# Rebalancing the low-part weight split between GpSimd and VectorE in the expert loop

A Trainium2 kernel in raw Bass, reviewed for correctness before it was run.

## The reference

~~~python
import jax, jax.numpy as jnp
from jax import lax
import numpy as np
D_MODEL = 1024
BATCH = 1
SEQ = 512
DEPTH = 1
GRID_W = 64
D_CONV = 512
CONV_K = 31
NA_HEADS = 8
NA_HEAD_DIM = 64
D_NA = NA_HEADS * NA_HEAD_DIM
D_IN = 2 * D_CONV + 3 * D_NA
D_MIX = D_CONV + D_NA
WIN_H = 8
WIN_W = 16
QB = WIN_W
KBW = 2 * WIN_W
N_COL_BLOCKS = GRID_W // QB
N_EXPERTS = 32
TOP_K = 4
D_FF = D_MODEL
SWIGLU_LIMIT = 7.0
SWIGLU_ALPHA = 1.702
MOE_BLOCK = 128
EPS = 1e-5
kernel_name = "hybrid_conformer_conv_natten2d_moe_encoder"
def rmsnorm(x, g):
    xf = x.astype(jnp.float32)
    y = xf * lax.rsqrt(jnp.mean(xf * xf, axis=-1, keepdims=True) + EPS) * g.astype(jnp.float32)
    return y.astype(x.dtype)
def conformer_conv(a, g, conv_w, conv_b, ln_g, ln_b):
    u = a * jax.nn.sigmoid(g)
    u = lax.conv_general_dilated(
        u, conv_w[:, None, :].astype(u.dtype), window_strides=(1,),
        padding=[(CONV_K // 2, CONV_K // 2)],
        dimension_numbers=("NWC", "WIO", "NWC"),
        feature_group_count=D_CONV) + conv_b
    uf = u.astype(jnp.float32)
    mu = jnp.mean(uf, axis=-1, keepdims=True)
    var = jnp.mean(jnp.square(uf - mu), axis=-1, keepdims=True)
    un = (uf - mu) * lax.rsqrt(var + EPS) * ln_g.astype(jnp.float32) + ln_b.astype(jnp.float32)
    return jax.nn.silu(un).astype(a.dtype)
def neighbourhood_attention(q, k, v, rpb):
    B, S, H, Dh = q.shape
    rows = S // GRID_W
    kh = min(WIN_H, rows)
    scale = Dh ** -0.5
    qg = q.reshape(B, rows, N_COL_BLOCKS, QB, H, Dh)
    kg = k.reshape(B, rows, GRID_W, H, Dh)
    vg = v.reshape(B, rows, GRID_W, H, Dh)
    col = jnp.arange(GRID_W, dtype=jnp.int32).reshape(N_COL_BLOCKS, QB)
    c0 = jnp.clip(col - WIN_W // 2, 0, GRID_W - WIN_W)
    blk_start = jnp.clip(jnp.arange(N_COL_BLOCKS, dtype=jnp.int32) * QB - WIN_W // 2, 0, GRID_W - KBW)
    key_col = blk_start[:, None] + jnp.arange(KBW, dtype=jnp.int32)[None, :]
    col_valid = (key_col[:, None, :] >= c0[:, :, None]) & (key_col[:, None, :] < c0[:, :, None] + WIN_W)
    dcol_idx = jnp.clip(key_col[:, None, :] - col[:, :, None], -(WIN_W - 1), WIN_W - 1) + (WIN_W - 1)
    valid = col_valid[None, :, None, :, None, :]
    def row_fn(args):
        i, q_row = args
        r0 = jnp.clip(i - kh // 2, 0, rows - kh)
        k_slab = lax.dynamic_slice_in_dim(kg, r0, kh, axis=1)
        v_slab = lax.dynamic_slice_in_dim(vg, r0, kh, axis=1)
        k_blk = k_slab[:, :, key_col]
        v_blk = v_slab[:, :, key_col]
        s = jnp.einsum("bnqhd,brnkhd->bnhqrk", q_row, k_blk,
                       preferred_element_type=jnp.float32) * scale
        drow_idx = r0 + jnp.arange(kh, dtype=jnp.int32) - i + (WIN_H - 1)
        bias = rpb[:, drow_idx[None, None, :, None], dcol_idx[:, :, None, :]]
        s = s + jnp.moveaxis(bias, 0, 1)[None].astype(jnp.float32)
        s = jnp.where(valid, s, jnp.float32(-1e30))
        p = jax.nn.softmax(s.reshape(B, N_COL_BLOCKS, H, QB, kh * KBW), axis=-1)
        p = p.reshape(B, N_COL_BLOCKS, H, QB, kh, KBW).astype(v.dtype)
        return jnp.einsum("bnhqrk,brnkhd->bnqhd", p, v_blk)
    out = lax.map(row_fn, (jnp.arange(rows, dtype=jnp.int32), jnp.moveaxis(qg, 1, 0)))
    return jnp.moveaxis(out, 0, 1).reshape(B, S, H * Dh)
def mixer(xn, w_in, b_in, conv_w, conv_b, ln_g, ln_b, rpb, w_out, b_out):
    B, S, _ = xn.shape
    proj = jnp.einsum("bsd,de->bse", xn, w_in) + b_in
    glu_a, glu_g, q, k, v = jnp.split(
        proj, [D_CONV, 2 * D_CONV, 2 * D_CONV + D_NA, 2 * D_CONV + 2 * D_NA], axis=-1)
    conv_out = conformer_conv(glu_a, glu_g, conv_w, conv_b, ln_g, ln_b)
    na_out = neighbourhood_attention(q.reshape(B, S, NA_HEADS, NA_HEAD_DIM),
                                     k.reshape(B, S, NA_HEADS, NA_HEAD_DIM),
                                     v.reshape(B, S, NA_HEADS, NA_HEAD_DIM), rpb)
    mixed = jnp.concatenate([conv_out, na_out], axis=-1)
    return jnp.einsum("bse,ed->bsd", mixed, w_out) + b_out
def moe(xn, w_router, b_router, w_gate, b_gate, w_up, b_up, w_down, b_down):
    B, S, D = xn.shape
    T = B * S
    xt = xn.reshape(T, D)
    logits = (xt @ w_router + b_router).astype(jnp.float32)
    top_vals, top_idx = lax.top_k(logits, TOP_K)
    gates = jax.nn.softmax(top_vals, axis=-1)
    tk = T * TOP_K
    exp_flat = top_idx.reshape(tk)
    tok_flat = jnp.arange(tk, dtype=jnp.int32) // TOP_K
    gate_flat = gates.reshape(tk)
    order = jnp.argsort(exp_flat)
    s_exp, s_tok, s_gate = exp_flat[order], tok_flat[order], gate_flat[order]
    sizes = jnp.bincount(exp_flat, length=N_EXPERTS).astype(jnp.int32)
    offsets = jnp.cumsum(sizes) - sizes
    padded = (sizes + MOE_BLOCK - 1) // MOE_BLOCK * MOE_BLOCK
    pad_ends = jnp.cumsum(padded)
    pad_offsets = pad_ends - padded
    dest = pad_offsets[s_exp] + jnp.arange(tk, dtype=jnp.int32) - offsets[s_exp]
    cap = tk + N_EXPERTS * MOE_BLOCK
    n_blocks = cap // MOE_BLOCK
    tok_pad = jnp.zeros((cap,), jnp.int32).at[dest].set(s_tok)
    gate_pad = jnp.zeros((cap,), jnp.float32).at[dest].set(s_gate)
    blk_exp = jnp.minimum(
        jnp.searchsorted(pad_ends, jnp.arange(n_blocks, dtype=jnp.int32) * MOE_BLOCK, side="right"),
        N_EXPERTS - 1).astype(jnp.int32)
    x_blocks = xt[tok_pad].reshape(n_blocks, MOE_BLOCK, D)
    def expert_block(args):
        xb, e = args
        gt = jnp.minimum(xb @ w_gate[e] + b_gate[e], SWIGLU_LIMIT)
        up = jnp.clip(xb @ w_up[e] + b_up[e], -SWIGLU_LIMIT, SWIGLU_LIMIT)
        hdn = (up + 1.0) * (gt * jax.nn.sigmoid(SWIGLU_ALPHA * gt))
        return hdn @ w_down[e] + b_down[e]
    y = lax.map(expert_block, (x_blocks, blk_exp)).reshape(cap, D)
    y = y * gate_pad[:, None].astype(y.dtype)
    out = jax.ops.segment_sum(y, tok_pad, num_segments=T)
    return out.reshape(B, S, D)
def setup_inputs(seed: int = 0) -> dict:
    key = jax.random.key(seed)
    ks = jax.random.split(key, 22)
    def nrm(k, shape, scale):
        return jax.random.normal(k, shape, jnp.float32) * scale
    return {
        "x": nrm(ks[0], (BATCH, SEQ, D_MODEL), 1.0),
        "g_mix": 1.0 + nrm(ks[1], (DEPTH, D_MODEL), 0.02),
        "w_in": nrm(ks[2], (DEPTH, D_MODEL, D_IN), D_MODEL ** -0.5),
        "b_in": nrm(ks[3], (DEPTH, D_IN), 0.01),
        "conv_w": nrm(ks[4], (DEPTH, CONV_K, D_CONV), CONV_K ** -0.5),
        "conv_b": nrm(ks[5], (DEPTH, D_CONV), 0.01),
        "ln_g": 1.0 + nrm(ks[6], (DEPTH, D_CONV), 0.02),
        "ln_b": nrm(ks[7], (DEPTH, D_CONV), 0.01),
        "rpb": nrm(ks[8], (DEPTH, NA_HEADS, 2 * WIN_H - 1, 2 * WIN_W - 1), 0.02),
        "w_out": nrm(ks[9], (DEPTH, D_MIX, D_MODEL), D_MIX ** -0.5),
        "b_out": nrm(ks[10], (DEPTH, D_MODEL), 0.01),
        "g_ffn": 1.0 + nrm(ks[11], (DEPTH, D_MODEL), 0.02),
        "w_router": nrm(ks[12], (DEPTH, D_MODEL, N_EXPERTS), D_MODEL ** -0.5),
        "b_router": nrm(ks[13], (DEPTH, N_EXPERTS), 0.01),
        "w_gate": nrm(ks[14], (DEPTH, N_EXPERTS, D_MODEL, D_FF), D_MODEL ** -0.5),
        "b_gate": nrm(ks[15], (DEPTH, N_EXPERTS, D_FF), 0.01),
        "w_up": nrm(ks[16], (DEPTH, N_EXPERTS, D_MODEL, D_FF), D_MODEL ** -0.5),
        "b_up": nrm(ks[17], (DEPTH, N_EXPERTS, D_FF), 0.01),
        "w_down": nrm(ks[18], (DEPTH, N_EXPERTS, D_FF, D_MODEL), D_FF ** -0.5),
        "b_down": nrm(ks[19], (DEPTH, N_EXPERTS, D_MODEL), 0.01),
        "g_final": 1.0 + nrm(ks[20], (D_MODEL,), 0.02),
    }
def reference(x, g_mix, w_in, b_in, conv_w, conv_b, ln_g, ln_b, rpb, w_out, b_out,
              g_ffn, w_router, b_router, w_gate, b_gate, w_up, b_up, w_down, b_down, g_final):
    h = x
    for l in range(DEPTH):
        xn = rmsnorm(h, g_mix[l])
        h = h + mixer(xn, w_in[l], b_in[l], conv_w[l], conv_b[l], ln_g[l], ln_b[l],
                      rpb[l], w_out[l], b_out[l])
        xn = rmsnorm(h, g_ffn[l])
        h = h + moe(xn, w_router[l], b_router[l], w_gate[l], b_gate[l], w_up[l], b_up[l],
                    w_down[l], b_down[l])
    return rmsnorm(h, g_final)
_drawn_inputs = setup_inputs
def setup_inputs(seed=0):
    import zlib
    import numpy as np
    out = dict(_drawn_inputs(seed))
    spreads = {}
    factors = {'ln_b': 4.794,
     'rpb': 4.608,
     'b_gate': 8.0,
     'b_up': 8.0,
     'b_down': 8.0,
     'g_final': 8.702,
     'b_in': 2.667}
    for name, (base, spread) in spreads.items():
        noise = np.random.default_rng([zlib.crc32(name.encode()), seed]).standard_normal(out[name].shape)
        drawn = base * np.exp(spread * noise) if base else spread * noise
        out[name] = __import__('jax').numpy.asarray(drawn.astype(out[name].dtype))
    for name, factor in factors.items():
        out[name] = (out[name] * factor).astype(out[name].dtype)
    return out
~~~

## The kernel before

This version passed the check below.

Parts that the change does not touch are left out, as marked.

~~~python
import numpy as np
import concourse.bass as bass
from concourse import mybir
from contextlib import ExitStack
F32 = mybir.dt.float32
DBG=[]
F32R = mybir.dt.float32r
BF16 = mybir.dt.bfloat16
I32 = mybir.dt.int32
U32 = mybir.dt.uint32
ALU = mybir.AluOpType
ACT = mybir.ActivationFunctionType
AX = mybir.AxisListType
P = 128
SEQ, D_MODEL = 512, 1024
GRID_W, N_ROWS = 64, 8
QB = 16
NQ = GRID_W // QB
D_CONV, CONV_K = 512, 31
PAD = CONV_K // 2
HEADS, HEAD_DIM = 8, 64
WIN_H, WIN_W = 8, 16
N_EXPERTS, TOP_K, D_FF = 32, 4, 1024
EPS = 1e-5
SWIGLU_LIMIT, SWIGLU_ALPHA = 7.0, 1.702
NEG = 1e30
KD = D_MODEL // P
CC = D_CONV // P
HALF = D_MODEL // 2
RPB_H, RPB_W = 2 * WIN_H - 1, 2 * WIN_W - 1
RPB_PITCH = 64
RUN = WIN_H * RPB_PITCH
CAP = 112
EXTRA = (SEQ - 1) // CAP
MAX_OVERFLOW = (SEQ * TOP_K - 1) // CAP
N_BLOCKS = N_EXPERTS + MAX_OVERFLOW
COLS = N_BLOCKS + 2 - N_BLOCKS % 2
NJ = NQ * TOP_K
UNITS = 7
PIECES, PIECE = 12, 2048
RAW_RING, SPLIT_RING = 6, 4
AHEAD = SPLIT_RING - 1
POOL_PIECES = (5, 11)
DVE_PIECES = [i for i in range(PIECES) if i not in POOL_PIECES]
def encoder_kernel(nc, x, g_mix, w_in, b_in, conv_w, conv_b, ln_g, ln_b, rpb, w_out, b_out,
                   g_ffn, w_router, b_router, w_gate, b_gate, w_up, b_up, w_down, b_down,
                   g_final, out):
    ctx = ExitStack()
    with ctx:
        def sb(name, shape, dt=F32):
            return ctx.enter_context(nc.sbuf_tensor(name, shape, dt))
        def sem(name):
            return ctx.enter_context(nc.semaphore(name))
        rpb_pad = nc.dram_tensor("rpb_pad", [QB, HEADS * RPB_H + 1, RPB_PITCH], F32, kind="Internal").ap()
        xn2_rows = nc.dram_tensor("xn2_rows", [SEQ, D_MODEL], F32, kind="Internal").ap()
        y_rows = nc.dram_tensor("y_rows", [N_BLOCKS * CAP, D_MODEL], F32, kind="Internal").ap()
        free = [-(-nc.sbuf_base // 64) * 64]
        def area(name, shape, dt=F32):
            at = free[0]
            align = 32
            size = int(np.prod(shape[1:])) * (2 if dt == BF16 else 4)
            free[0] = at + -(-size // align) * align
            DBG.append((name, at, size))
            return nc.alloc_sbuf_tensor_at(name, shape, dt, offset=at), at
        def sb(name, shape, dt=F32):
            return area(name, shape, dt)[0]
        def over(name, at, word, shape, dt=F32R):
            return nc.alloc_sbuf_tensor_at(name, shape, dt, offset=at + 4 * word)
        h = sb("h", [P, NQ, D_MODEL])
        ring, ring_at = area("ring", [P, UNITS, KD * HALF])
        area_a, a_at = area("area_a", [P, 4096])
        area_q, q_at = area("area_q", [P, 2048])
        area_k, k_at = area("area_k", [P, 2048])
        area_v, v_at = area("area_v", [P, 2048])
        area_u, u_at = area("area_u", [P, CC * (SEQ + 2 * PAD)])
        area_m, m_at = area("area_m", [P, 4096])
        area_t, t_at = area("area_t", [P, HEADS * 384])
        w_high = over("w_high", ring_at, 0, [P, SPLIT_RING, PIECE])
        w_raw = over("w_raw", ring_at, 2 * 4096, [P, RAW_RING, PIECE], F32)
        w_low = over("w_low", ring_at, 5 * 4096, [P, SPLIT_RING, PIECE])
        bias_gu = over("bias_gu", a_at, 0, [P, D_MODEL])
        bias_d = over("bias_d", a_at, 1024, [P, D_MODEL])
        xT_high = over("xT_high", k_at, 0, [P, KD, CAP])
        xT_low = over("xT_low", k_at, 1024, [P, KD, CAP])
        hT_high = over("hT_high", m_at, 2048, [P, KD, CAP])
        hT_low = over("hT_low", m_at, 3072, [P, KD, CAP])
        pos_1h = over("pos_1h", t_at, 0, [P, NJ, CAP])
        blk_1h = over("blk_1h", t_at, NJ * CAP, [P, NJ, COLS])
        iota_i = over("iota_i", m_at, 1024, [P, 384], I32)
        iota_u = area_m[:, 1408:1792]
        before = area_m[:, 1792:1920]
        def unit(s):
            return ring[:, s, :].rearrange("p (k f) -> p k f", k=KD)
        xnT = area_a[:, :].rearrange("p (k t) -> p k t", k=KD)
        qT = area_q[:, :].rearrange("p (k t) -> p k t", k=4)
        kT = area_k[:, :].rearrange("p (k t) -> p k t", k=4)
        v_sb = area_v[:, :].rearrange("p (n f) -> p n f", n=NQ)
        u_pad = area_u[:, :].rearrange("p (c t) -> p c t", c=CC)
        mixedT = area_m[:, :].rearrange("p (k t) -> p k t", k=KD)
        xn_tile = area_q[:, :].rearrange("p (b d) -> p b d", b=2)
        gmix_row = area_k[:, 0:1024]
        bout_row = area_k[:, 1024:2048]
        zeros = ring[:, 6, 0:D_MODEL]
        sg = area_v[:, 0:1024].rearrange("p (b t) -> p b t", b=2)
        stage = area_m[:, 0:1024].rearrange("p (s q) -> p s q", s=8)
        raw_bias = area_m[:, 2048:3072].rearrange("p (b t) -> p b t", b=2)
        mask = area_m[:, 3072:3072 + 896]
        sq = area_u[:, 0:1024].rearrange("p (b t) -> p b t", b=2)
        ln_rs = area_u[:, 1024:1536]
        silu_sig = area_u[:, 1536:2048]
        convT_out = [area_u[:, 0:512], area_u[:, 512:1024], area_u[:, 1024:1536], area_a[:, 3584:4096]]
        T_mid = area_t[:, :].rearrange("p (h t) -> p h t", h=HEADS)
        T_edge = ring[:, 0, :].rearrange("p (h e t) -> p h e t", h=HEADS, e=2)
        S_sb = area_a[:, 0:1152].rearrange("p (b t) -> p b t", b=3)
        P_sb = area_a[:, 1152:2304].rearrange("p (b t) -> p b t", b=3)
        PT_sb = area_a[:, 2304:3072].rearrange("p (b t) -> p b t", b=2)
        O_sb = area_a[:, 3072:3584]
        wr = area_t[:, 2048:2304].rearrange("p (k e) -> p k e", k=KD)
        br_row = area_t[:, 2304:2336]
        xn2 = area_a[:, :].rearrange("p (n d) -> p n d", n=NQ)
        xn2T = [a[:, :].rearrange("p (b k t) -> p b k t", b=2, k=KD) for a in (area_q, area_k)]
        gffn_row = area_v[:, 0:1024]
        gfin_row = area_v[:, 1024:2048]
        xg = area_m[:, 0:1024]
        y_sb = area_m[:, 1024:2048]
        bias_stage = area_v[:, 0:1024]
        g_lim = area_t[0:CAP, 0:1024].rearrange("p (b f) -> p b f", b=2)
        g_silu = area_t[0:CAP, 1024:2048].rearrange("p (b f) -> p b f", b=2)
        u_lim = area_q[0:CAP, 0:1024].rearrange("p (b f) -> p b f", b=2)
        h_tok = area_q[0:CAP, 1024:2048].rearrange("p (b f) -> p b f", b=2)
        exp_1h = area_u[:, 0:512].rearrange("p (i e) -> p i e", i=NJ)
        picked = area_u[:, 512:1024].rearrange("p (i e) -> p i e", i=NJ)
        cmp = area_u[:, 1024:1024 + MAX_OVERFLOW * N_EXPERTS]
        junk_norm = [area_t[:, 0:1024], area_t[:, 1024:2048]]
        junk = area_t[:, 0:1024]
        y_tok = ring[:, :, :].rearrange("p s f -> p (s f)").rearrange("p (i d) -> p i d", d=D_MODEL)
        rpb_tile = area_t[0:HEADS * RPB_H + 1, 2048:2048 + RPB_PITCH]
        neg_max, row_max, row_sum = (area_u[:, 2048 + 32 * i:2080 + 32 * i] for i in range(3))
        late_at = NJ * (CAP + COLS)
        top_val = area_t[:, late_at:late_at + 32].rearrange("p (n j) -> p n j", n=NQ)
        top_idx = over("top_idx", t_at, late_at + 32, [P, NQ, 8], U32)
        chosen = over("chosen", t_at, late_at + 64, [P, NQ, N_EXPERTS], BF16)
        tok_tab = over("tok_tab", t_at, late_at + 128, [CAP, COLS], I32)
        gates = area_t[:, late_at + 128 + COLS:late_at + 144 + COLS].rearrange("p (n j) -> p n j", n=NQ)
        gate_neg, gate_sum = (area_t[:, late_at + 144 + COLS + NQ * i:late_at + 148 + COLS + NQ * i] for i in range(2))
        first_slot, pos_i, slot = (over(name, t_at, 2048 + NJ * i, [P, NJ], I32)
                                   for i, name in enumerate(("first_slot", "pos_i", "slot")))
        ovf_exp = over("ovf_exp", t_at, 2048 + 3 * NJ, [1, MAX_OVERFLOW], I32)
        e_idx, rank, first_j, extra_j, is_extra, blk, pos, tmp_j = (area_q[:, NJ * i:NJ * (i + 1)] for i in range(8))
        counts, n_extra, first_extra, ovf_exp_f = (area_q[:, 128 + 32 * i:160 + 32 * i] for i in range(4))
        ovf_exp_f = ovf_exp_f[0:1, 0:MAX_OVERFLOW]
        cum = area_q[:, 256:256 + 4 * N_EXPERTS].rearrange("p (b e) -> p b e", b=2)
        ident = sb("ident", [P, P])
        mean_w, mean_at = area("mean_w", [P, P])
        selector = over("selector", mean_at, 0, [P, CAP])
        is_expert = sb("is_expert", [P, N_EXPERTS])
        ones_b = sb("ones_b", [P, P], BF16)
        before_b = sb("before_b", [P, P], BF16)
        colT = sb("colT", [P, 32])
        convT = sb("convT", [P, P])
        logits = convT[:, :].rearrange("p (n e) -> p n e", n=NQ)
        bq = sb("bq", [P, 4])
        p_int = sb("p_int", [P, 3], I32)
        c_flt = sb("c_flt", [P, 2])
        win_lo = sb("win_lo", [P, 3])
        win_hi = sb("win_hi", [P, 3])
        iota_f = sb("iota_f", [P, 128])
        thresholds = sb("thresholds", [P, EXTRA])
        tok_id = sb("tok_id", [P, NQ])
        minus_half = sb("minus_half", [P, 1])
        eps_col = sb("eps_col", [P, 1])
        ss = sb("ss", [P, 3 * NQ])
        ms = sb("ms", [P, 3 * NQ])
        rstd = sb("rstd", [P, 3 * NQ])
        row_inv = sb("row_inv", [P, 32])
        tok_now = sb("tok_now", [CAP, 1], I32)
        n_ovf = sb("n_ovf", [1, 1], I32)
        bank = [ctx.enter_context(nc.psum_tensor(f"bank{i}", [P, 512], F32)) for i in range(8)]
        x_loaded = [sem(f"x_loaded{n}") for n in range(NQ)]
        win_loaded = [sem(f"win_loaded{i}") for i in range(5)]
        wout_loaded = sem("wout_loaded")
        raw_piece = [sem(f"raw_piece{i}") for i in range(RAW_RING)]
        rows_loaded = sem("rows_loaded")
        bout_loaded = sem("bout_loaded")
        stage_loaded = sem("stage_loaded")
        router_loaded = sem("router_loaded")
        norm_rows_loaded = sem("norm_rows_loaded")
        rpb_tile_loaded = sem("rpb_tile_loaded")
        rpb_stored = sem("rpb_stored")
        raw_loaded = sem("raw_loaded")
        consts_ready = sem("consts_ready")
        iotas_ready = sem("iotas_ready")
        upad_zeroed = sem("upad_zeroed")
        rpb_zeroed = sem("rpb_zeroed")
        mask_step = sem("mask_step")
        ss_ready = sem("ss_ready")
        ms_ready = sem("ms_ready")
        rstd_ready = sem("rstd_ready")
# ... lines 199 to 295 left out
        def wait_low(eng, b, i):
            if i in POOL_PIECES:
                eng.wait_ge(low_pool, len(POOL_PIECES) * b + POOL_PIECES.index(i) + 1)
            else:
                eng.wait_ge(low_dve, len(DVE_PIECES) * b + DVE_PIECES.index(i) + 1)
        def keys_of(n):
            return max(n - 1, 0), min(n + 2, NQ)
        def table_of(n, hd):
            if n == 0:
                return T_edge[:, hd, 0, :]
            if n == NQ - 1:
                return T_edge[:, hd, 1, :]
            return T_mid[:, hd, :]
        steps = [(n, hd) for n in range(NQ) for hd in range(HEADS)]
        NS = len(steps)
        block = ctx.enter_context(nc.Block())
        @block.sync
        def _(sp):
            for n in range(NQ):
                sp.dma_start(h[:, n, :], x_blocks[n]).then_inc(x_loaded[n], 16)
            for i, col in enumerate((1, 0, 2, 3, 4)):
                sp.dma_start(unit(1 + i), win_v[:, :, col * HALF:(col + 1) * HALF]).then_inc(win_loaded[i], 16)
            sp.wait_ge(rpb_tile_loaded, 16)
            for c in range(QB):
                sp.dma_start(rpb_pad[c], rpb_tile[:, :]).then_inc(rpb_stored, 16)
            sp.wait_ge(rpb_stored, 16 * QB)
            copy_size = (HEADS * RPB_H + 1) * RPB_PITCH
            for pair in range(HEADS // 2):
                if pair:
                    sp.wait_ge(tables_ready, 6 * pair)
                for r in range(N_ROWS):
                    start = (2 * pair * RPB_H + WIN_H - 1 - r) * RPB_PITCH + QB - 1
                    src = bass.AP(rpb_pad.tensor, rpb_pad.offset + start,
                                  [[copy_size - 1, QB], [RPB_H * RPB_PITCH, 2], [1, RUN]])
                    sp.dma_start(raw_bias[r * QB:(r + 1) * QB, :, :], src).then_inc(raw_loaded, 16)
            spare = y_rows[N_EXPERTS * CAP:, :].rearrange("(p i) (j f) -> p (i j) f", p=CAP, f=D_MODEL)
            sp.wait_ge(zeros_ready, 1)
            sp.dma_start(spare, zeros[0:CAP].unsqueeze(1).to_broadcast([CAP, spare.shape[1], spare.shape[2]])).then_inc(y_stored, 16)
            sp.wait_ge(y_stored, 16)
            sp.dma_start(unit(6), wout_v[:, :, 0:HALF]).then_inc(wout_loaded, 16)
            sp.wait_ge(proj_done, 8)
            sp.dma_start(unit(1), wout_v[:, :, HALF:]).then_inc(wout_loaded, 16)
            def load(i, e):
                src = piece_src(i, e)
                dst = w_raw[:, i % RAW_RING, :].rearrange("p (k f) -> p k f", f=src.shape[2])
                sp.dma_start(dst, src).then_inc(raw_piece[i % RAW_RING], 16)
            for i in range(2):
                load(i, 0)
            for g, i in ((12, 2), (16, 4)):
                sp.wait_ge(proj_done, g)
                load(i, 0)
                load(i + 1, 0)
            for i in range(RAW_RING, PIECES):
                wait_low(sp, 0, i - RAW_RING)
                load(i, 0)
            def weights(b, e):
                for i in range(PIECES):
                    if i < RAW_RING:
                        wait_low(sp, b - 1, i + RAW_RING)
                    else:
                        wait_low(sp, b, i - RAW_RING)
                    load(i, e)
            with sp.Fori(1, N_EXPERTS) as b:
                weights(b, b)
            sp.wait_ge(overflow_ready, 2)
            trips = sp.value_load(n_ovf[0:1, 0:1], min_val=0, max_val=MAX_OVERFLOW)
            with sp.If(trips > 0):
                with sp.Fori(N_EXPERTS, trips + N_EXPERTS) as b:
                    e = sp.value_load(ovf_exp[0:1, bass.ds(b - N_EXPERTS, 1)], min_val=0, max_val=N_EXPERTS - 1)
                    weights(b, e)
            for n in range(NQ):
                sp.wait_ge(final_ready, n + 1)
                sp.dma_start(out_blocks[n], y_tok[:, n * TOP_K, :]).then_inc(out_stored, 16)
            sp.wait_ge(out_stored, 16 * NQ)
        @block.gpsimd
        def _(pool):
            g = nc.gpsimd
            g.memset(minus_half[:, :], -0.5).then_inc(consts_ready, 1)
            g.memset(ident[:, :], 0.0).then_inc(consts_ready, 1)
            g.memset(ones_b[:, :], 1.0).then_inc(consts_ready, 1)
            g.memset(before, 1.0).then_inc(consts_ready, 1)
            g.memset(mean_w[:, :], 1.0 / D_CONV).then_inc(consts_ready, 1)
            g.memset(eps_col[:, :], EPS).then_inc(consts_ready, 1)
            pool.wait_ge(consts_ready, 6)
            g.affine_select(out=ident[:, :], in_=ident[:, :], compare_op=ALU.not_equal, fill=1.0,
                            base=0, pattern=[[-1, P]], channel_multiplier=1).then_inc(consts_ready, 1)
            g.affine_select(out=before, in_=before, compare_op=ALU.is_gt, fill=0.0,
                            base=0, pattern=[[1, P]], channel_multiplier=-1).then_inc(consts_ready, 1)
            g.memset(zeros, 0.0).then_inc(zeros_ready, 1)
            g.memset(rpb_tile[:, :], 0.0).then_inc(rpb_zeroed, 1)
            g.iota(iota_i[:, :], [[QB, 3], [0, N_ROWS], [1, QB]], base=0, channel_multiplier=0).then_inc(iotas_ready, 1)
            pool.wait_ge(consts_ready, 8)
            g.tensor_copy(before_b[:, :], before).then_inc(consts_ready, 1)
            g.iota(p_int[:, 0:1], [[0, 1]], base=0, channel_multiplier=1).then_inc(iotas_ready, 1)
            g.iota(iota_f[:, :], [[1, 128]], base=0, channel_multiplier=0,
                   allow_small_or_imprecise_dtypes=True).then_inc(iotas_ready, 1)
            g.iota(tok_id[:, :], [[P, NQ]], base=0, channel_multiplier=1,
                   allow_small_or_imprecise_dtypes=True).then_inc(iotas_ready, 1)
            g.iota(thresholds[:, :], [[CAP, EXTRA]], base=CAP, channel_multiplier=0,
                   allow_small_or_imprecise_dtypes=True).then_inc(iotas_ready, 1)
            g.memset(area_u[:, :], 0.0).then_inc(upad_zeroed, 1)
            pool.wait_ge(rpb_zeroed, 1)
            pool.dma_start(rpb_tile[0:HEADS * RPB_H, QB:QB + RPB_W],
                           rpb[0].rearrange("h a b -> (h a) b")).then_inc(rpb_tile_loaded, 16)
            def rstd_of(i, ready):
                g.tensor_scalar(ms[:, i:i + 1], ss[:, i:i + 1], 1.0 / D_MODEL, EPS, ALU.mult, ALU.add).then_inc(ms_ready, 1)
                pool.wait_ge(ms_ready, i + 1)
                g.tensor_tensor(rstd[:, i:i + 1], ms[:, i:i + 1], minus_half[:, :], ALU.pow).then_inc(rstd_ready, 1)
            for n in range(NQ):
                pool.wait_ge(ss_ready, n + 1)
                rstd_of(n, ss_ready)
            pool.wait_ge(bout_loaded, 16)
            for n in range(NQ):
                pool.wait_ge(xn_ready, n + 1)
                g.tensor_tensor(h[:, n, :], h[:, n, :], bout_row, ALU.add).then_inc(xb_ready, 1)
            pool.wait_ge(mask_step, 13)
            for hd in range(HEADS):
                pool.wait_ge(raw_loaded, 16 * N_ROWS * (hd // 2 + 1))
                raw = raw_bias[:, hd % 2, :].rearrange("p (r w) -> p r w", r=N_ROWS)
                for kind, (dst, m0, m1, o) in enumerate(((T_mid[:, hd, :], 0, 3, 0), (T_edge[:, hd, 0, :], 1, 3, 384),
                                                         (T_edge[:, hd, 1, :], 0, 2, 640))):
                    w = (m1 - m0) * P
                    src = raw[:, :, m0 * QB:m1 * QB].rearrange("p r (m c) -> p m r c", c=QB)
                    g.tensor_tensor(dst.rearrange("p (m r c) -> p m r c", r=N_ROWS, c=QB), src,
                                    mask[:, o:o + w].rearrange("p (m r c) -> p m r c", r=N_ROWS, c=QB),
                                    ALU.add).then_inc(tables_ready, 1)
            for c in range(CC):
                pool.wait_ge(ln_rs_ready, 1)
                g.tensor_tensor(mixedT[:, c, :], mixedT[:, c, :], ln_rs, ALU.mult).then_inc(ln_scaled, 1)
            for c in range(CC):
                pool.wait_ge(silu_sig_ready, c + 1)
                g.tensor_scalar(mixedT[:, c, :], mixedT[:, c, :], colT[:, 24 + c:25 + c], colT[:, 28 + c:29 + c],
                                ALU.mult, ALU.add).then_inc(ln_affine, 1)
                pool.wait_ge(ln_affine, c + 1)
                natural = [a.rearrange("p (r n q) -> p n r q", n=NQ, q=QB) for a in (mixedT[:, c, :], silu_sig)]
                g.tensor_tensor(convT_out[c].rearrange("p (n r q) -> p n r q", n=NQ, q=QB), *natural, ALU.mult).then_inc(silu_ready, 1)
            for n in range(NQ):
                pool.wait_ge(ss2_ready, n + 1)
                rstd_of(NQ + n, ss2_ready)
            def gather(b):
                g.tensor_copy(tok_now[:, :], tok_tab[:, bass.ds(b, 1)])
                pool.drain()
                g.indirect_dma_start(out=xg[0:CAP, :], out_offset=None, in_=xn2_rows,
                                     in_offset=bass.IndirectOffsetOnAxis(ap=tok_now[:, 0:1], axis=0)).then_inc(xg_loaded, 16)
            pool.wait_ge(table_ready, 1)
            pool.wait_ge(xn2_stored, 16 * NQ)
            pool.wait_ge(wout_done, 2 * NQ)
            gather(0)
            def select(e):
                g.tensor_copy(selector[:, :], is_expert[:, bass.ds(e, 1)].to_broadcast([P, CAP])).then_inc(selector_ready, 1)
            def low_part(b, i):
                pool.wait_ge(high_ready, PIECES * b + i + 1)
                g.tensor_tensor(w_low[:, i % SPLIT_RING, :], w_raw[:, i % RAW_RING, :],
                                w_high[:, i % SPLIT_RING, :].bitcast(F32), ALU.subtract).then_inc(low_pool, 1)
            def silu(b, half):
                pool.wait_ge(g_sig_ready, 2 * b + half + 1)
                g.tensor_tensor(g_silu[:, half], g_lim[:, half], g_silu[:, half], ALU.mult).then_inc(g_silu_ready, 1)
            def pool_block(b, next_e=None):
                pool.wait_ge(xg_loaded, 16 * (b + 1))
                pool.wait_ge(xg_transposed, b + 1)
                gather(b + 1)
                silu(b, 0)
                low_part(b, 5)
                silu(b, 1)
                low_part(b, 11)
                if next_e is not None:
                    pool.wait_ge(piece_used, PIECES * b + 9)
                    select(next_e)
            select(0)
            pool_block(0, 1)
            with pool.Fori(1, N_EXPERTS - 1) as b:
                pool_block(b, b + 1)
            pool_block(N_EXPERTS - 1)
            pool.wait_ge(overflow_ready, 2)
            trips = pool.value_load(n_ovf[0:1, 0:1], min_val=0, max_val=MAX_OVERFLOW)
            with pool.If(trips > 0):
                with pool.Fori(N_EXPERTS, trips + N_EXPERTS) as b:
                    e = pool.value_load(ovf_exp[0:1, bass.ds(b - N_EXPERTS, 1)], min_val=0, max_val=N_EXPERTS - 1)
                    pool.wait_ge(piece_used, PIECES * b)
                    select(e)
                    pool_block(b)
            pool.wait_ge(slot_ready, 1)
            pool.wait_ge(y_stored, 16 * (trips + N_EXPERTS + 1))
            g.tensor_tensor(slot[:, :], first_slot[:, :], pos_i[:, :], ALU.add).then_inc(slot_ready, 1)
            pool.wait_ge(slot_ready, 2)
            for i in range(NJ):
                g.indirect_dma_start(out=y_tok[:, i, :], out_offset=None, in_=y_rows,
                                     in_offset=bass.IndirectOffsetOnAxis(ap=slot[:, i:i + 1], axis=0)).then_inc(y_back[i // TOP_K], 16)
            for n in range(NQ):
                pool.wait_ge(ss3_ready, n + 1)
                rstd_of(2 * NQ + n, ss3_ready)
        @block.scalar
        def _(act):
            s = nc.scalar
            act.dma_start(gmix_row, row_bcast(g_mix, D_MODEL)).then_inc(rows_loaded, 16)
            act.dma_start(stage[0:20, 0, :], b_in[0].rearrange("(c p) -> c p", p=P)).then_inc(stage_loaded, 16)
            for i, vec in enumerate((conv_b, ln_g, ln_b)):
                act.dma_start(stage[20 + CC * i:20 + CC * (i + 1), 0, :],
                              vec[0].rearrange("(c p) -> c p", p=P)).then_inc(stage_loaded, 16)
            act.dma_start(stage[0:CONV_K * CC, 1, :],
                          conv_w[0].rearrange("k (c p) -> (k c) p", p=P)).then_inc(stage_loaded, 16)
            act.dma_start(bout_row, row_bcast(b_out, D_MODEL)).then_inc(bout_loaded, 16)
            def xnT_half(n):
                act.wait_ge(xn_transposed, 2 * n + 2)
                s.copy(xnT[:, 4:8, n * P:(n + 1) * P],
                       bank[4 + (2 * n + 1) % 4][:, :].rearrange("p (k t) -> p k t", k=4)).then_inc(xnT_act, 1)
            def pT_out(j):
                m0, m1 = keys_of(steps[j][0])
                w = (m1 - m0) * P
                act.wait_ge(p_transposed, j + 1)
                s.copy(PT_sb[:, 1, 0:w], bank[6][:, 0:w]).then_inc(pT_act, 1)
            for n in range(NQ):
                act.wait_ge(x_loaded[n], 16)
                if n:
                    act.wait_ge(ss_ready, n)
                s.activation(junk_norm[n % 2], h[:, n, :], ACT.Square, accum_out=ss[:, n:n + 1]).then_inc(ss_ready, 1)
            for n in range(NQ):
                xnT_half(n)
            act.wait_ge(cols_ready, 1)
            for c in range(CC):
                act.wait_ge(proj_done, 2 * c + 1)
                if c >= 2:
                    act.wait_ge(glu_ready, 4 * (c - 1))
                s.activation(sg[:, c % 2, :], bank[2 * c % 4][:, :], ACT.Sigmoid, bias=colT[:, 4 + c:5 + c]).then_inc(act_evac, 1)
            act.wait_ge(bq_ready, 1)
            for i in range(4):
                act.wait_ge(proj_done, 8 + i + 1)
                s.activation(qT[:, i, :], bank[i][:, :], ACT.Identity, bias=bq[:, i:i + 1], scale=HEAD_DIM ** -0.5).then_inc(act_evac, 1)
            act.wait_ge(xb_ready, NQ)
            for i in range(4):
                act.wait_ge(proj_done, 12 + i + 1)
                s.activation(kT[:, i, :], bank[i][:, :], ACT.Identity, bias=colT[:, 12 + i:13 + i]).then_inc(act_evac, 1)
            act.wait_ge(glu_ready, 16)
            for n in range(NQ):
                act.wait_ge(proj_done, 16 + n + 1)
                s.copy(v_sb[:, n, :], bank[n][:, :]).then_inc(act_evac, 1)
            for c in range(CC):
                act.wait_ge(centred, c + 1)
                if c >= 2:
                    act.wait_ge(var_part, c - 1)
                s.activation(sq[:, c % 2, :], mixedT[:, c, :], ACT.Square).then_inc(squared, 1)
            act.wait_ge(var_part, CC)
            s.activation(ln_rs, bank[5][:, :], ACT.Sqrt, bias=eps_col[:, :]).then_inc(std_ready, 1)
            for i in range(NS):
                n, hd = steps[i]
                m0, m1 = keys_of(n)
                w = (m1 - m0) * P
                act.wait_ge(neg_max_ready, i + 1)
                if i >= 3:
                    act.wait_ge(p_transposed, i - 2)
                s.activation(P_sb[:, i % 3, 0:w], S_sb[:, i % 3, 0:w], ACT.Exp, bias=neg_max[:, i:i + 1],
                             accum_out=row_sum[:, i:i + 1]).then_inc(exp_ready, 1)
                j = i - 2
                if j >= 1 and j % 2:
                    pT_out(j)
                if i == 8:
                    for c in range(CC):
                        act.wait_ge(ln_scaled, c + 1)
                        if c >= 1:
                            act.wait_ge(silu_ready, c)
                        s.activation(silu_sig, mixedT[:, c, :], ACT.Sigmoid, bias=colT[:, 28 + c:29 + c],
                                     scale=colT[:, 24 + c:25 + c]).then_inc(silu_sig_ready, 1)
            pT_out(NS - 1)
            act.wait_ge(pv_done, NS)
            act.dma_start(br_row, row_bcast(b_router, N_EXPERTS)).then_inc(router_loaded, 16)
            act.dma_start(wr[:, :, :], w_router[0].rearrange("(k p) e -> p k e", p=P)).then_inc(router_loaded, 16)
            act.dma_start(gffn_row, row_bcast(g_ffn, D_MODEL)).then_inc(norm_rows_loaded, 16)
            act.dma_start(gfin_row, row_bcast(g_final, D_MODEL)).then_inc(norm_rows_loaded, 16)
            def square2(n):
                act.wait_ge(h_ready, 2 * n + 2)
                if n:
                    act.wait_ge(ss2_ready, n)
                s.activation(junk, h[:, n, :], ACT.Square, accum_out=ss[:, NQ + n:NQ + n + 1]).then_inc(ss2_ready, 1)
            def xn2T_half(n):
                act.wait_ge(xn2_ready, n + 1)
                act.dma_start(xn2_rows[n * P:(n + 1) * P, :], xn2[:, n, :]).then_inc(xn2_stored, 16)
                act.wait_ge(xn2_transposed, 2 * n + 2)
                s.copy(xn2T[n // 2][:, n % 2, 4:8, :],
                       bank[4 + (2 * n + 1) % 3][:, :].rearrange("p (k t) -> p k t", k=4)).then_inc(xn2T_act, 1)
            square2(0)
            square2(1)
            xn2T_half(0)
            square2(2)
            xn2T_half(1)
            square2(3)
            xn2T_half(2)
            xn2T_half(3)
            def high_part(b, i, first=False):
                act.wait_ge(raw_piece[i % RAW_RING], 16 * (2 * b + i // RAW_RING + 1))
                if not (first and i <= AHEAD):
                    act.wait_ge(piece_used, PIECES * b + i - AHEAD)
                s.copy(w_high[:, i % SPLIT_RING, :], w_raw[:, i % RAW_RING, :]).then_inc(high_ready, 1)
            act.wait_ge(wout_done, 2 * NQ)
            for i in range(AHEAD):
                high_part(0, i, first=True)
            for n in range(NQ):
                act.wait_ge(top_ready, n + 1)
                s.mul(gate_neg[:, n:n + 1], top_val[:, n, 0:1], -1.0).then_inc(gate_exp, 1)
                act.wait_ge(gate_exp, 2 * n + 1)
                s.activation(gates[:, n, :], top_val[:, n, 0:TOP_K], ACT.Exp, bias=gate_neg[:, n:n + 1],
                             accum_out=gate_sum[:, n:n + 1]).then_inc(gate_exp, 1)
            act.wait_ge(xn2_transposed, 2 * NQ)
            act.wait_ge(xn2_stored, 16 * NQ)
            for i, mat in enumerate((b_gate, b_gate, b_up, b_up)):
                act.dma_start(bias_stage[32 * i:32 * i + 32, :], mat[0]).then_inc(bias_rows_loaded, 16)
            act.wait_ge(bias_rows_loaded, 64)
            s.copy(bias_gu[:, :], bias_stage).then_inc(bias_high, 1)
            act.wait_ge(bias_split, 2)
            for i in range(2):
                act.dma_start(bias_stage[32 * i:32 * i + 32, :], b_down[0]).then_inc(bias_rows_loaded, 16)
            act.wait_ge(bias_rows_loaded, 96)
            s.copy(bias_d[0:64, :], bias_stage[0:64, :]).then_inc(bias_high, 1)
            def rows_out(b):
                for half in range(2):
                    s.copy(y_sb[0:CAP, half * HALF:(half + 1) * HALF], bank[4 + half][0:CAP, :]).then_inc(y_ready, 1)
                act.wait_ge(y_ready, 2 * b + 2)
                act.dma_start(y_rows[bass.ds(b * CAP, CAP), :], y_sb[0:CAP, :]).then_inc(y_stored, 16)
            def sigmoid(b, half):
                act.wait_ge(g_limited, 2 * b + half + 1)
                s.activation(g_silu[:, half], g_lim[:, half], ACT.Sigmoid, scale=SWIGLU_ALPHA).then_inc(g_sig_ready, 1)
# ... lines 616 to 666 left out
        def _(dve):
# ... lines 668 to 801 left out
            top(3)
            def low_part(b, i):
                if i in DVE_PIECES:
                    dve.wait_ge(high_ready, PIECES * b + i + 1)
# ... lines 806 to 822 left out
            for i in range(AHEAD):
                low_part(0, i)
            dve.wait_ge(rank_done, 1)
            then(v.tensor_copy(counts[:, :], bank[0][:, NQ * 32:NQ * 32 + 32]))
# ... lines 827 to 895 left out
            def dve_block(b, has_next=True):
                for i in range(PIECES):
# ... lines 898 to 905 left out
                    if i + AHEAD < PIECES:
                        low_part(b, i + AHEAD)
                    elif has_next:
                        low_part(b + 1, i + AHEAD - PIECES)
                    if i == 6:
                        hT_low_part(b, 0)
# ... lines 912 to 920 left out
            with dve.If(trips > 0):
                with dve.Fori(N_EXPERTS, trips + N_EXPERTS) as b:
                    for i in range(AHEAD):
                        low_part(b, i)
                    dve_block(b, has_next=False)
            dve.wait_ge(gates_ready, 1)
# ... lines 927 to 1151 left out
_INS = ['x', 'g_mix', 'w_in', 'b_in', 'conv_w', 'conv_b', 'ln_g', 'ln_b', 'rpb', 'w_out', 'b_out', 'g_ffn',
        'w_router', 'b_router', 'w_gate', 'b_gate', 'w_up', 'b_up', 'w_down', 'b_down', 'g_final']
def kernel(**inputs):
# ... lines 1155 to 1160 left out
    for name in _INS:
        a = _np.ascontiguousarray(inputs[name])
        arrays[f"in_{name}"] = a
        args.append(nc.dram_tensor(f"in_{name}", a.shape, _mybir.dt.from_np(a.dtype), kind="ExternalInput").ap())
    args.append(nc.dram_tensor("out_0", (1, SEQ, D_MODEL), F32, kind="ExternalOutput").ap())
# ... lines 1166 to 1169 left out
~~~

## The change

Each expert's weights stream through in twelve pieces, and each piece is split into a rounded high part and a residual low part. The residual subtractions were shared between VectorE and GpSimd, with pieces 5 and 11 on GpSimd. This version leaves only piece 11 on GpSimd and gives piece 5 to VectorE, so that GpSimd's gather, SiLU products and expert selection are not held behind a large subtraction. The GpSimd block now walks `POOL_PIECES` around the second SiLU half, so the split can be tuned from one constant.

~~~diff
--- before.py
+++ after.py
@@ -39,9 +39,9 @@
 UNITS = 7
 PIECES, PIECE = 12, 2048
 RAW_RING, SPLIT_RING = 6, 4
 AHEAD = SPLIT_RING - 1
-POOL_PIECES = (5, 11)
+POOL_PIECES = (11,)
 DVE_PIECES = [i for i in range(PIECES) if i not in POOL_PIECES]
 def encoder_kernel(nc, x, g_mix, w_in, b_in, conv_w, conv_b, ln_g, ln_b, rpb, w_out, b_out,
                    g_ffn, w_router, b_router, w_gate, b_gate, w_up, b_up, w_down, b_down,
                    g_final, out):
@@ -454,11 +454,15 @@
                 pool.wait_ge(xg_loaded, 16 * (b + 1))
                 pool.wait_ge(xg_transposed, b + 1)
                 gather(b + 1)
                 silu(b, 0)
-                low_part(b, 5)
+                for i in POOL_PIECES:
+                    if i < 7:
+                        low_part(b, i)
                 silu(b, 1)
-                low_part(b, 11)
+                for i in POOL_PIECES:
+                    if i >= 7:
+                        low_part(b, i)
                 if next_e is not None:
                     pool.wait_ge(piece_used, PIECES * b + 9)
                     select(next_e)
             select(0)
~~~

## The check

The check is the build for the chip, then a run in the instruction-level simulator with its race detector on. The run must end, and the outputs must be finite and agree with the reference within bounds. The ways it can end:

A. it passes
B. a data race: two accesses to the same memory (SBUF, PSUM or DRAM) that nothing orders, a PSUM bank conflict among them
C. a semaphore race: a wait that different increments can meet, or an increment or clear that is not ordered with a wait and can change what the wait sees
D. deadlock or hang: instructions wait on each other for ever, whether the build finds the cycle, the simulator stops, or the run times out
E. NaN or inf turns up in an output or on the way
F. wrong values: finite, but they differ from the reference by more than the check allows
G. a read of memory that was never written or still holds another tile's data, or an access out of bounds
H. the build refuses the kernel: no space, an operand or instruction that the hardware rules do not allow, or a check of the builder such as low-precision accumulation
I. the chip stops the program with an error

## The review, before the run

The change moves one instruction per block, the subtraction for piece 5, from the Pool queue to the DVE queue. The risks are a missing or doubled producer, wrong wait thresholds, lost ordering on the rings, and a cycle among in-order queues.

**Producer coverage.** `DVE_PIECES` is derived from `POOL_PIECES`, so it becomes 0..10. DVE's `low_part` is guarded by `if i in DVE_PIECES`. Its calls cover 0..2 ahead of a block and 3..11 through `low_part(b, i + AHEAD)`. Piece 5 is issued at i=2, and piece 11 is skipped at i=8. On Pool the `i < 7` loop is empty and the `i >= 7` loop gives `low_part(b, 11)`. Each piece has exactly one producer.

**Counts.** `wait_low` uses `len(DVE_PIECES) * b + DVE_PIECES.index(i) + 1`, now 11b+i+1 for pieces 0..10. For piece 11 it waits `low_pool` ≥ b+1. DVE gives 11 increments per block and Pool gives one. Through block 0 the totals are 11 and 1, and piece 0 of block 1 waits for 12. Overflow blocks keep the same absolute b, so the formula continues. No visible wait hard-codes the old 10 or 2, and each semaphore keeps a single incrementing engine.

**`w_raw` ring.** Piece 5 sits in slot 5, which piece 11 reuses. SP's `load(11)` first does `wait_low(sp, b, 5)`, now on `low_dve`. That subtraction follows `high_ready` ≥ 12b+6, so both the ACT read and the DVE read are finished before the DMA overwrites the slot. The next block's piece 5 waits for `low_pool` from piece 11 of block b-1. This is safe.

**`w_low` ring.** Piece 5 uses slot 1, after piece 1. DVE waits for `high_ready`. ACT issued that copy only after `piece_used` ≥ 12b+2, so PE is done with piece 1. Piece 9 has the same chain with `piece_used` ≥ 12b+6. Piece 11 on Pool uses slot 3 after `piece_used` ≥ 12b+8. This is safe.

**Ordering that Pool loses.** Pool no longer waits for `high_ready` 12b+6 between its two SiLU halves. `silu(b, 1)` has its own `g_sig_ready` ≥ 2b+2, which orders it after ACT's sigmoid and DVE's clamp. `select(next_e)` waits for `piece_used` 12b+9. `gather(b + 1)` waits for `xg_loaded` and `xg_transposed`. None relied on piece 5.

**Tail.** `y_tok` covers `w_high` and most of `w_raw`. The gathers wait for `y_stored` of every block, which follows PE's use of every piece and so every subtraction. Moving the reader of piece 5 does not open this chain, provided PE waits on each piece through `wait_low`.

**Deadlock: the least trusted place.** DVE now blocks at i=2 for `high(b,5)`, where it formerly passed straight through. ACT needs `raw_piece[5]` and `piece_used` ≥ 12b+2 for that copy, and the low parts that pieces 0 and 1 need are already issued. A cycle would need two things in the omitted code. ACT would have to place `sigmoid(b, 0)` before `high_part(b, 5)`, and DVE would have to issue the first clamp only at i≥3.

Pool's order and `hT_low_part(b, 0)` at i=6 suggest that gate half 0 occupies pieces 0 and 1. Its clamp then belongs at i=1 or 2, in the lines ahead of the `low_part` call, so it precedes low 5 in either ACT order. Pool gains no circular wait, since its two SiLU halves only follow ACT.

**Numerics and legality.** It is the same fp32 subtraction into the same F32R tile, already done by DVE for ten pieces. Routing is untouched. The threshold `1 * b + 0 + 1` has the shape of the existing `b + 1` waits. No allocation changes. The largest `low_dve` value is 11 × 50 = 550, below existing counts such as 16·2·50 on `raw_piece`.

Chances: A 0.88, B 0.03, C 0.01, D 0.05, E 0.005, F 0.01, G 0.005, H 0.01, I 0.00.

Forecast: A

## The result

The version passed the check.

## An earlier try

An earlier version of this change failed with a data race:

~~~text
RaceCondition: Single-core race (core 0)
WRITE(w_low_60) without proper synchronization with prior op WRITE(w_low_60) which is DVE instruction #374, but this WRITE is only synchronized with DVE instructions through #373.
Prior Instruction I-1945 : DVE TensorTensor wait:S[high_ready]>=6 out=[dt.float32r@w_low_60_set+2048:[[8192, 128], [1, 2048]]] in=[dt.float32@w_raw_59_set+10240:[[12288, 128], [1, 2048]], dt.float32@w_high_58_set+2048:[[8192, 128], [1, 2048]]] op=AluOpType.subtract  update:S[low_dve]++1
Current Instruction I-540 :  PL TensorTensor wait:S[high_ready]>=6 out=[dt.float32r@w_low_60_set+2048:[[8192, 128], [1, 2048]]] in=[dt.float32@w_raw_59_set+10240:[[12288, 128], [1, 2048]], dt.float32@w_high_58_set+2048:[[8192, 128], [1, 2048]]] op=AluOpType.subtract  update:S[low_pool]++1
~~~

From that version to this one:

~~~diff
--- before.py
+++ after.py
@@ -34,19 +34,19 @@
 EXTRA = (SEQ - 1) // CAP
 MAX_OVERFLOW = (SEQ * TOP_K - 1) // CAP
 N_BLOCKS = N_EXPERTS + MAX_OVERFLOW
 COLS = N_BLOCKS + 2 - N_BLOCKS % 2
 NJ = NQ * TOP_K
 UNITS = 7
 PIECES, PIECE = 12, 2048
 RAW_RING, SPLIT_RING = 6, 4
 AHEAD = SPLIT_RING - 1
-POOL_PIECES = (8,)
+POOL_PIECES = (11,)
 DVE_PIECES = [i for i in range(PIECES) if i not in POOL_PIECES]
 def encoder_kernel(nc, x, g_mix, w_in, b_in, conv_w, conv_b, ln_g, ln_b, rpb, w_out, b_out,
                    g_ffn, w_router, b_router, w_gate, b_gate, w_up, b_up, w_down, b_down,
                    g_final, out):
     ctx = ExitStack()
     with ctx:
         def sb(name, shape, dt=F32):
             return ctx.enter_context(nc.sbuf_tensor(name, shape, dt))
         def sem(name):
@@ -449,21 +449,25 @@
                                 w_high[:, i % SPLIT_RING, :].bitcast(F32), ALU.subtract).then_inc(low_pool, 1)
             def silu(b, half):
                 pool.wait_ge(g_sig_ready, 2 * b + half + 1)
                 g.tensor_tensor(g_silu[:, half], g_lim[:, half], g_silu[:, half], ALU.mult).then_inc(g_silu_ready, 1)
             def pool_block(b, next_e=None):
                 pool.wait_ge(xg_loaded, 16 * (b + 1))
                 pool.wait_ge(xg_transposed, b + 1)
                 gather(b + 1)
                 silu(b, 0)
-                low_part(b, 5)
+                for i in POOL_PIECES:
+                    if i < 7:
+                        low_part(b, i)
                 silu(b, 1)
-                low_part(b, 11)
+                for i in POOL_PIECES:
+                    if i >= 7:
+                        low_part(b, i)
                 if next_e is not None:
                     pool.wait_ge(piece_used, PIECES * b + 9)
                     select(next_e)
             select(0)
             pool_block(0, 1)
             with pool.Fori(1, N_EXPERTS - 1) as b:
                 pool_block(b, b + 1)
             pool_block(N_EXPERTS - 1)
             pool.wait_ge(overflow_ready, 2)
~~~

## Which parts matter

Each of these was run through the same check:

- the change without its part at lines 43 to 43 (from `POOL_PIECES = (5, 11)`) of the kernel before: passed the check
- the change without its part at lines 458 to 460 (from `low_part(b, 5)`) of the kernel before: failed with a data race ("RaceCondition: Single-core race (core 0) / WRITE(w_low_60) without proper synchronization with prior op WRITE(w_low_60) which is DVE instruction #374, but this WRITE is only synchronized with DVE instructions through #373. / Prior Instruction I-1945 : DVE TensorTensor wait:S[high_ready]>=6 out=[dt.float32r@w_low_60_set+2048:[[8192, 128], [1, 2048]]] in=[dt.float32@w_raw_59_set+10240:[[12288, 128], [1, 2048]], dt.float32@w_high_58_set+2048:[[8192, 128], [1, 2048]]] op=AluOpType.subtract  update:S[low_dve]++1")

## Why

It holds because the change alters the list and the Pool code that must agree with it together, and the thresholds in `wait_low` are computed from that list.

**One producer per piece.** VectorE's `low_part` is guarded by `if i in DVE_PIECES`, and `DVE_PIECES` is every index not in `POOL_PIECES`. With `POOL_PIECES = (11,)`, VectorE writes pieces 0 to 10. In `pool_block` the `if i < 7` loop emits nothing and the `if i >= 7` loop emits `low_part(b, 11)`. Nothing is written twice or left out.

**The slip that breaks it.** The run with the new constant but the old `low_part(b, 5)` and `low_part(b, 11)` failed with a data race on `w_low`, and so did the earlier try with `POOL_PIECES = (8,)`. Both instructions in the message wait for `high_ready` at 6, which is 12·0 + 5 + 1, so this is piece 5 of block 0. The offsets agree: `w_low` +2048 is slot 5 % 4 = 1, and `w_raw` +10240 is slot 5.

VectorE had gained piece 5 and Pool had kept it. Both wait on the same `high_ready` value, and neither waits for the other. The two subtractions have the same operands, but two unordered writes are still a race.

The reverse run, new loops with the old `(5, 11)`, passed. There the loops emit piece 5 between the SiLU halves and piece 11 after them, as before. The loops are therefore a neutral rewrite by themselves, and they keep Pool's pieces in step with the constant. They do not make every value safe: where Pool issues a piece relative to its SiLU waits must still be checked for each value.

**Thresholds.** `wait_low` asks `low_dve` for 11b + i + 1 and `low_pool` for b + 1. VectorE adds 11 per block and Pool adds one. With the hard-coded calls kept, Pool would add two per block, and piece 5's increment could meet the wait meant for piece 11. Under `(8,)`, piece 8 would also have no writer. Both consequences are not run, because the race stops the program first.

**`w_raw` reuse.** `load(11)` overwrites slot 5 only after `wait_low(sp, b, i - RAW_RING)` for piece 5. That wait is now on `low_dve`, incremented by the instruction that reads the slot. The next block's `load(5)` waits for piece 11 through `low_pool`.

**`w_low` reuse.** ACT's `high_part(b, 5)` waits for `piece_used` at 12b + 2, so piece 1, the previous user of slot 1, is consumed. VectorE then waits for `high_ready` at 12b + 6 before it writes the slot.

**VectorE waiting earlier.** At i = 2 VectorE now waits for `high_ready` of piece 5, where it used to continue. If ACT's first sigmoid came before that copy in its queue, and the clamp it needs came after the wait in VectorE's queue, the two would block each other. The lines that fix this order are left out; the passing run shows that it does not happen on the path taken.

**Not settled.** Nothing shown says whether the check's routing made `trips` positive, so the overflow blocks may not have run. The PE code that waits for the low parts is left out, so its use of `wait_low` is inferred from the pass.

## On a chip

By the Trainium skill's SBUF page, a VectorE instruction with two SBUF inputs and a GpSimd instruction that reads SBUF can block each other on the shared port, so the speed effect of moving piece 5 must be measured on a chip. Nothing shown says how closely the simulator's fp32 subtraction into an F32R tile matches the chip's.

## The review in hindsight

The forecast was right. The deciding step was the producer check: "Each piece has exactly one producer." It was reached by reading the derived `DVE_PIECES`, the guard in VectorE's `low_part` and the two new Pool loops side by side. The run without the loops shows that this was the property at stake, since piece 5 then had two writers and raced.

The counts were worked out with numbers: 11b + i + 1 for VectorE and b + 1 for Pool. The `w_raw` reuse was tied to `wait_low` on the new semaphore.

The review gave the least trust to deadlock and closed that point by inference: "suggest that gate half 0 occupies pieces 0 and 1". The lines that would prove it are left out, so 0.05 was a fair reserve. The pass closes it for the path that ran.

One thing could have been added. The review listed a doubled producer as a risk but did not say that the constant alone, without the second hunk, would create one. The old lines `low_part(b, 5)` and `low_part(b, 11)` show it.

## What to carry to other kernels

When a constant decides which engine does which share of the work, search for every place that names a share by a literal number. If one engine follows the list and another keeps a literal, a piece can get two writers or none; the two failed runs above raced on a piece with two writers. After the edit, list the producer of each piece and recompute each semaphore's increments per trip against the formula of its waits. Also check whether the engine that gained the work now waits earlier in its queue for something that depends on its own later instructions.
